# A change to a kernel

A Trainium2 kernel in raw Bass. Each change is traced through the code before it is run; then its result is given, and at the end why.

## The inputs

From the reference program:

~~~python
D_MODEL = 1024
BATCH = 1
SEQ = 256
DEPTH = 2
N_EVEN = (DEPTH + 1) // 2
N_ODD = DEPTH // 2
MLA_HEADS = 8
MLA_Q_RANK = 384
MLA_KV_RANK = 256
MLA_NOPE = 64
MLA_ROPE = 32
MLA_V = 64
MLA_QK = MLA_NOPE + MLA_ROPE
Q_BLOCK = 128
RET_HEADS = 8
RET_DK = 64
RET_DV = 64
RET_CHUNK = 128
RET_DECAY_BASE = 5.0
GLA_HEADS = 4
GLA_DK = 128
GLA_DV = 256
GLA_GATE_RANK = 16
GLA_TAU = 16.0
GLA_CHUNK = 64
D_FF = 2816
CONV_W = 3
ROPE_THETA = 10000.0
EPS = 1e-6
EVEN_SPLIT = (MLA_Q_RANK, MLA_KV_RANK, MLA_ROPE,
              RET_HEADS * RET_DK, RET_HEADS * RET_DK, RET_HEADS * RET_DV, RET_HEADS * RET_DV)
EVEN_IN = MLA_Q_RANK + MLA_KV_RANK + MLA_ROPE + 2 * RET_HEADS * RET_DK + 2 * RET_HEADS * RET_DV
EVEN_OUT = MLA_HEADS * MLA_V + RET_HEADS * RET_DV
ODD_SPLIT = (GLA_HEADS * GLA_DK, GLA_HEADS * GLA_DK, GLA_HEADS * GLA_DV, GLA_HEADS * GLA_DV,
             GLA_GATE_RANK, GLA_GATE_RANK)
ODD_OUT = GLA_HEADS * GLA_DV
GRID_W = 64
CTX_LEN = 256
ATT_HEADS = 8
def setup_inputs(seed=0):
    out = dict(first_inputs(seed))
    for name, value in second_inputs(seed + 1).items():
        if name != "x":
            out[name + "_2"] = value
    return out
def setup_inputs(seed=0):
    import zlib
    import numpy as np
    out = dict(_drawn_inputs(seed))
    spreads = {}
    factors = {'mla_q_norm': 8.0,
     'mla_kv_norm': 8.0,
     'mla_q_head_norm': 8.0,
     'mla_k_head_norm': 8.0,
     'ret_out_norm': 4.107,
     'gla_b_gate_fwd': 3.365,
     'gla_b_gate_bwd': 3.527,
     'gla_out_norm': 3.943,
     'ffn_conv_b': 3.226,
     'norm1_g_2': 7.67,
     'norm2_g_2': 5.42,
     'conv_b_2': 64.0,
     'attn_sink_2': 8.0,
     'g_att_2': 8.0,
     'g_ml_2': 8.0,
     'b_router_2': 6.631,
     'final_g_2': 7.998}
    for name, (base, spread) in spreads.items():
        noise = np.random.default_rng([zlib.crc32(name.encode()), seed]).standard_normal(out[name].shape)
        drawn = base * np.exp(spread * noise) if base else spread * noise
        out[name] = jnp.asarray(drawn.astype(out[name].dtype))
    for name, factor in factors.items():
        out[name] = (out[name] * factor).astype(out[name].dtype)
    return out
~~~

## The kernel

This version passes the check below. Parts that the changes do not touch are left out, as marked.

~~~python
from collections import namedtuple
from contextlib import ExitStack
import numpy as np
import concourse.bass as bass
from concourse import mybir
from concourse.alu_op_type import AluOpType as ALU
ACT = mybir.ActivationFunctionType
AX = mybir.AxisListType
F32 = mybir.dt.float32
I32 = mybir.dt.int32
F32R = mybir.dt.float32r
BF16 = mybir.dt.bfloat16
P = 128
T = 256
TT = T // P
D = 1024
# ... lines 17 to 21 left out
MH, MQK, MNOPE, MROPE, MV = 8, 96, 64, 32, 64
CQ, CKV = 384, 256
EVEN = dict(cq=0, ckv=384, kr=640, rq=672, rk=1184, rv=1696, rg=2208, end=2720)
ODD = dict(q=0, k=512, v=1024, r=2048, gf=3072, gb=3088, end=3104)
RH, RD = 8, 64
GH, GK, GV, GC, GR, TAU = 4, 128, 256, 64, 16, 16.0
AH, AG, AD = 8, 2, 64
LH, LK, LV = 4, 64, 128
CAP = 15.0
# ... lines 31 to 36 left out
COLS = {}
# ... lines 38 to 85 left out
NORM = {"even": ONE, "ffn0": ONE, "odd": ONE, "ffn1": ONE, "n1_0": [(1, q) for q in range(4)] + ONE,
# ... lines 87 to 138 left out
class Lane:
    def __init__(self, engine, sig, name):
        self.engine, self.sig, self.order, self.steps, self.told = engine, sig, sig(name), 0, {}
    def step(self, ins):
# ... lines 143 to 148 stand in the diff
        self.engine.wait_ge(self.sig(name), self.told[name])
    def wait(self, name, n):
        self.engine.wait_ge(self.sig(name), n)
def build(nc, A, out):
    ctx = ExitStack()
    with ctx:
# ... lines 155 to 157 left out
        def sig(name):
            if name not in sems:
                sems[name] = ctx.enter_context(nc.semaphore(name))
            return sems[name]
        def sb_twice(name, shape):
            at = -(-nc.sbuf_base // 32) * 32
# ... lines 164 to 171 left out
        temp = sb("temp", [P, 1024])
# ... lines 173 to 176 left out
        stat = sb("stat", [P, 96])
        passes = sb("passes", [P, 2], I32)
        ps = ctx.enter_context(nc.psum_tensor("ps", [P, 8, 512], F32))
# ... lines 180 to 196 left out
        pe_ = area(areaA, 0, TT, EVEN["end"])
# ... lines 198 to 202 left out
        mix0 = area(areaB, 4096, TT, D)
        cT = area(areaB, 6144, 5, T)
        relp, relm = area(areaA, 10560, TT, T), area(areaB, 7424, TT, T)
# ... lines 206 to 209 left out
        decay = area(extra_f, 0, RH, TT, T)
        sdec = area(areaB, 0, 2, 2, TT * T)
        roT, rsq = area(areaB, 2048, 2, T), area(areaB, 2560, 2, TT * 2, RD)
# ... lines 213 to 219 left out
        gqk = area(areaA, 6208, 8, T)
        la = area(areaA, 8256, 2, TT, 512)
        gaT = area(areaA, 10880, T)
        kdT = area(areaB, 0, 2, TT, 512)
# ... lines 224 to 229 left out
        gst = [area(extra_f, 1536 * i, 2, 3, GV) for i in range(2)]
# ... lines 231 to 233 left out
        mix2 = area(areaA, 7184, 4, D)
# ... lines 235 to 245 left out
        lw = [area(hflat, 2048, 4, T), area(areaB, 3072, 4, T)]
# ... lines 247 to 263 left out
        before, slots = moe_const[:, 0:P], moe_const[:, P:2 * P]
# ... lines 265 to 271 left out
        lden = stat[:, 84:92].rearrange("p (k t d) -> p k t d", k=2, t=TT)
        bank_full = [sig(f"bank{b}_full") for b in range(8)]
        bank_free = [sig(f"bank{b}_free") for b in range(8)]
        slot_full = [sig(f"slot{s}_full") for s in range(SLOTS)]
        chunk_used = sig("chunk_used")
        uses, bank_uses, turn = {}, [0] * 8, [0, 6]
# ... lines 278 to 284 left out
        STILES = {0: [2, 3, 0, 1], 1: [2, 3]}
        def lsteps(l):
            return [(sq, x, d) for sq in range(2 - l) for x in range(LH) for d in range(2)]
# ... lines 288 to 290 left out
        mla_p, mla_pT = area(hflat, 0, 3, T), area(hflat, 768, 3, T)
        Half = namedtuple("Half", "unit pair tile keys ctx")
        def halves(l):
            own = [Half(j, j, t, 4, False) for j in range(4) for t in range(2)]
            return own if l else own + [Half(4 + j, j, 2 + t, 2, True) for j in range(4) for t in range(2)]
        pair_p = area(hflat, 2048, 4, 2 * T)
# ... lines 297 to 302 stand in the diff
                if bank is None:
# ... lines 304 to 309 left out
                if u.nth:
                    pe.wait_ge(bank_free[bank], u.nth)
# ... lines 312 to 449 left out
            def transpose_mix(l, f, tiles, bank=None):
                tag, n = f"mix{l}", 4 * l + len(tiles)
                pe.wait_ge(sig("mix_att" if f < 4 else "mix_ready"), n)
# ... lines 453 to 456 left out
            def ffn(tag, wa, wb, wd, halves, early=lambda: None, each=lambda m: None):
# ... lines 458 to 484 left out
                for c in range(KF // 2):
# ... lines 486 to 492 left out
                    order = [(kk, x) for x in every for kk in range(2)] if tail else [(kk, x) for kk in range(2) for x in every]
                    pe.wait_ge(sig("hidden_ready"), hidden[0] + 2 * c + (2 if tail else 1))
                    for n, (kk, m0) in enumerate(order):
# ... lines 496 to 498 left out
                        if halves == 1:
                            key, at, last = m0 // 2, (m0 % 2) * T, m0 % 2 == 1
                        else:
                            key, at, last = m0, 0, True
# ... lines 503 to 518 left out
            def attend_mla():
                def scores(n):
                    t, x = MLA[n]
                    u = take("mla", "s", n, bank=n % 2)
                    if n == 0:
                        keep_warm(u, 16)
                        pe.wait_ge(sig("mla_qT"), 4)
# ... lines 526 to 532 stand in the diff
                    full(m, u)
                def pv(n):
# ... lines 535 to 541 stand in the diff
                    if hd == 7:
# ... lines 543 to 565 left out
            def attend_pairs(l):
                hv = halves(l)
# ... lines 568 to 583 left out
                            full(mm(ps[:, us[hd].bank, c0:c0 + P], ident, wmask[:, w.tile, c0:c0 + P], False, True), us[hd])
# ... lines 585 to 599 stand in the diff
                            m = mm(ps[64 * hd:64 * hd + 64, u.bank, 0:T],
                                   p2[:, k + (2 if w.ctx else 0), 640 + 64 * (w.pair // 2):704 + 64 * (w.pair // 2)],
# ... lines 602 to 608 stand in the diff
                    full(m, u)
                scores(0)
                scores(1)
                for n in range(len(hv)):
# ... lines 613 to 697 left out
            def ret_scores(p):
# ... lines 699 to 703 left out
                for s in range(TT):
                    for hd in range(2):
                        b0 = RD * hd
                        m = mm(ps[:, us[hd].bank, s * T:(s + 1) * T], rT[b0:b0 + RD, 4 + p, s * P:(s + 1) * P],
                               rT[b0:b0 + RD, p, :])
                        if s == TT - 1:
                            full(m, us[hd])
# ... lines 711 to 717 stand in the diff
                        m = mm(ps[RD * hd:RD * hd + RD, u.bank, 0:T], pe_[:, s, a:a + RD],
                               sdec[:, p % 2, hd, s * T:(s + 1) * T], s == 0, s == TT - 1)
# ... lines 720 to 774 left out
            def gla_b(n):
                x, d = n // 2, n % 2
                u = take("gla_b", n)
                v = ps[:, u.bank, :].rearrange("p (w a c) -> p w a c", w=2, a=TT)
                for t in range(TT):
# ... lines 780 to 786 stand in the diff
                    mm(ps[:, u.bank, t * GV:(t + 1) * GV], gA[:, x % 2, t, :],
                       po[:, t, ODD["v"] + x * GV:ODD["v"] + (x + 1) * GV], True, False)
                    for c, d in ((0, 1), (1, 1), (1, 0)) if t == 0 else ((2, 0), (3, 0), (2, 1)):
                        b0 = GC * (c % 2)
                        m = mm(ps[b0:b0 + GC, u.bank, t * GV:(t + 1) * GV], gqkx[x % 2][:, d, 0, c * GC:(c + 1) * GC],
# ... lines 792 to 821 left out
            for n in range(2 * GH):
# ... lines 823 to 837 left out
                pe.wait_ge(sig("gla_qk"), n + 1)
# ... lines 839 to 852 left out
            for l in range(2):
# ... lines 854 to 911 left out
                steps = lsteps(l)
                def row_max(n):
                    sq, x, d = steps[n]
# ... lines 915 to 930 left out
                for n, (sq, x, d) in enumerate(steps):
# ... lines 932 to 935 left out
                        transpose_mix(l, f, mixed, bank=1 + 2 * (f % 2))
# ... lines 937 to 943 stand in the diff
                        for i in tiles:
                            m = mm(ps[:, u.bank, t * 129:t * 129 + 129], lp[n % 2][:, i, t * P:(t + 1) * P],
                                   vaug[:, STILES[sq][i], x, :], i == tiles[0], i == tiles[-1])
# ... lines 947 to 1024 left out
            for b in range(4):
                if bank_uses[b]:
                    pe.wait_ge(bank_free[b], bank_uses[b])
# ... lines 1028 to 1102 left out
        def _(sp):
# ... lines 1104 to 1108 left out
            for n, (src, view, _, _) in enumerate(chunks):
# ... lines 1110 to 1112 left out
                sp.dma_start(view, A["stream"][at:end].rearrange("(p n) -> p n", p=P)).then_inc(slot_full[n % SLOTS], 16)
# ... lines 1114 to 1138 left out
        def _(pool):
# ... lines 1140 to 1151 left out
            pool.dma_start(areaB[:, 7424:7936], C[:, CST["relm"]:CST["relm"] + 512]).then_inc(sig("even_loaded"), 16)
# ... lines 1153 to 1159 left out
            def split_hidden(n, src, hi, lo):
# ... lines 1161 to 1163 left out
                pool.tensor_tensor(lo, src, hi.bitcast(F32), ALU.subtract).then_inc(sig("hidden_ready"), 1)
# ... lines 1165 to 1205 left out
        def look(engine, *key):
            u = uses[key]
            engine.wait_ge(bank_full[u.bank], u.nth + 1)
            return u
        def free(lane, ins, u, name=None):
            ins.then_inc(bank_free[u.bank], 1)
            lane.engine.wait_ge(bank_free[u.bank], u.nth + 1)
            if name:
                lane.engine.sem_inc(sig(name), 1)
        def evacuate(lane, copy, ahead, first, last, tag, c0, c1, tiles, mine, dst, name):
# ... lines 1216 to 1223 left out
            lane.engine.sem_inc(sig(name), 1)
# ... lines 1225 to 1231 left out
        def pv_done(engine, n):
# ... lines 1233 to 1235 left out
            else:
                engine.wait_ge(sig("att_pv"), sum(1 for i in MLA[:n + 1] if i[1] < 7))
        @block.scalar
        def _(act):
            L = Lane(act, sig, "act_step")
            def copy(dst, src):
                return act.activation(dst, src, ACT.Copy)
            added = [0]
            def squares(tag, a=0, b=None):
                steps = NORM[tag]
# ... lines 1246 to 1269 left out
            def rstd(v, n):
                L.step(act.activation(v, v, ACT.Sqrt, bias=eps, scale=1.0 / n))
            def attend_mla():
                for n, (t, hd) in enumerate(MLA):
                    L.wait("att_m", n + 1)
# ... lines 1275 to 1286 stand in the diff
                        free(L, copy(rT[:, 4 * g:4 * g + 4, t * P:(t + 1) * P],
                                     ps[:, u.bank, :].rearrange("p (a b) -> p a b", a=4)), u, "ret_T")
                    fill(1)
            def attend_pairs(l):
                hv = halves(l)
                def copy_pT(n):
# ... lines 1293 to 1314 stand in the diff
                        hi_upto(first_split[f"out{l}"] + n - 1)
                copy_pT(len(hv) - 1)
# ... lines 1317 to 1334 left out
            def pairs_hi(tag, fps, gain):
                for fp in fps:
# ... lines 1337 to 1341 left out
                    for f in (2 * fp, 2 * fp + 1):
                        L.tell(act.activation(h_hi[:, 0, f, :], ps[:, u.bank, (f % 2) * T:(f % 2 + 1) * T], ACT.Copy,
                                              scale=gain(f)), "mixT_hi")
            def mixT_hi(l, fs):
                nh = 2 - l
                for f in fs:
                    u = look(act, f"mix{l}", "mixT", f)
                    L.tell(act.activation(h_hi[:, 0:nh, f, :],
                                          ps[:, u.bank, 0:nh * T].rearrange("p (a b) -> p a b", a=nh), ACT.Copy,
                                          scale=mix_gain(l, f)), "mixT_hi")
# ... lines 1352 to 1418 left out
            L.wait("heads_sumsq", 1)
# ... lines 1420 to 1429 left out
            L.wait("heads_sumsq", 2)
# ... lines 1431 to 1450 left out
            for p in range(4):
                u = look(act, "ret_b", p)
                if p >= 2:
                    L.wait("heads_sumsq", 1 + p)
# ... lines 1455 to 1460 left out
                L.wait("heads_sumsq", 3 + p)
# ... lines 1462 to 1506 left out
            def gla_ex(n):
                u = look(act, "gla_b", n)
# ... lines 1509 to 1516 stand in the diff
                    L.step(act.activation(temp[:, 0:GV], ps[:, u.bank, t * GV:(t + 1) * GV], ACT.Square,
                                          accum_out=stat[:, 4 * t + x:4 * t + x + 1]))
# ... lines 1519 to 1555 left out
            L.wait("gla_kdT", 4)
# ... lines 1557 to 1563 stand in the diff
                    gla_ex(n + 2)
# ... lines 1565 to 1577 left out
            for l in range(2):
# ... lines 1579 to 1586 left out
                for g in range(4):
                    ins = act.activation(gates[0:4, g, :], ps[32 * g:32 * g + 4, u.bank, :], ACT.Tanh,
                                         bias=cols[0:4, COLS["b_gates"] + 4 * l + g:COLS["b_gates"] + 4 * l + g + 1],
                                         scale=1.0 / CAP)
# ... lines 1591 to 1622 left out
                lc = temp[:, 672:736].rearrange("p (t w d h) -> p t w d h", t=4, w=2, d=2)
                steps, tiles = lsteps(l), range(4) if l == 0 else range(TT)
                def exponentials(n):
                    sq, x, d = steps[n]
# ... lines 1627 to 1654 stand in the diff
                        exponentials(n + 1)
                    else:
# ... lines 1657 to 1666 stand in the diff
                    if l == 0 and n in (6, 7):
                        mix_att((2 * n - 12, 2 * n - 11))
                    if l == 0 and n in MIX_AT:
                        mixT_hi(l, [MIX_AT.index(n)])
# ... lines 1671 to 1676 stand in the diff
                act.sem_inc(sig("merge_rstd"), 1)
                if l == 1:
                    mix_att(tiles)
# ... lines 1680 to 1706 left out
            def turned(i, n):
                act.wait_ge(sig("moe_turn"), i * (NE * NP) + (n + 1))
                act.wait_ge(sig("moe_hidden"), i * (NE * NP) + (n + 1))
                act.activation(mturn[:, n % 2, :], ps[:, 3, 0:NM], ACT.Copy).then_inc(sig("moe_turned"), 1)
            def expert_hi(i, n):
# ... lines 1712 to 1714 left out
                copy(ring_hi[:, (moe["split"] + n) % HIS, :], ring[:, s, :]).then_inc(sig("weights_hi"), 1)
            def expert_out(e, a):
                act.activation(yexp[0][:, 512 * a:512 * a + 512], ps[:, 2 + a, :], ACT.Copy,
                               scale=wcur[:, e % 2:e % 2 + 1]).then_inc(sig("yexp_hi"), 1)
# ... lines 1719 to 1759 left out
        def _(dve):
            L = Lane(dve, sig, "dve_step")
            S, TTN, TS, STT = L.step, dve.tensor_tensor, dve.tensor_scalar, dve.scalar_tensor_tensor
            def copy(dst, src):
                return dve.tensor_copy(dst, src)
            def bc(v, axis, shape):
                return v.unsqueeze(axis).broadcast_to(shape)
# ... lines 1767 to 1803 left out
            def rope(x1, x2, y1, y2, c, s, t1, t2, c2=None, s2=None):
# ... lines 1805 to 1809 left out
                S(TTN(y2, y2, t1, ALU.add))
            def attend_mla():
# ... lines 1812 to 1823 stand in the diff
                                bc(stat[:, 48 + a:56 + a], 2, [P, 8, 64]), ALU.mult), u, "heads_mix")
                score_max(0)
                score_max(1)
                for n in range(len(MLA)):
                    if n + 2 < len(MLA):
                        score_max(n + 2)
# ... lines 1830 to 1840 stand in the diff
                output(len(MLA) - 1)
            def attend_pairs(l):
                hv = halves(l)
                def score_max(n):
                    w, i = hv[n], 2 * n
                    for hd in range(2):
# ... lines 1847 to 1879 stand in the diff
                score_max(1)
                for n in range(len(hv)):
                    copy_pT(n)
                    if n + 2 < len(hv):
# ... lines 1884 to 1999 left out
            dve.sem_inc(sig("heads_sumsq"), 1)
# ... lines 2001 to 2015 left out
            dve.sem_inc(sig("heads_sumsq"), 1)
# ... lines 2017 to 2031 left out
            for n in range(6):
                if n < 4:
                    for hd in range(2):
                        u = look(dve, "ret_s", n, hd)
# ... lines 2036 to 2044 stand in the diff
                    p = n - 1
                    if n == 4:
# ... lines 2047 to 2062 stand in the diff
                for m in range(KD):
                    lo_upto(first_split[tag] + min(m // 2 + 3, 4))
# ... lines 2065 to 2080 left out
            def modulate(i):
                if i < len(MOD_COLUMNS):
# ... lines 2083 to 2087 left out
                    for a in range(2):
                        for x in range(1 if l == 1 and c >= 8 else 2):
                            S(dve.tensor_tensor_reduce(out=temp[:, :], in0=chunk[1][:, a * D:(a + 1) * D], in1=cond_rows[:, x, :],
                                                       scale=1.0, scalar=0.0, op0=ALU.mult, op1=ALU.add,
                                                       accum_out=mods[:, l, 2 * c + a, x:x + 1]))
# ... lines 2093 to 2132 left out
            norm(1, lambda hf, k: col("mix_odd", k), split=True)
            S(dve.memset(gA, 0.0))
# ... lines 2135 to 2151 stand in the diff
            lo_upto(j + 6)
            u = look(dve, "gla_g", 0)
            free(L, copy(gaT[0:2 * GR, :], ps[0:2 * GR, u.bank, 0:T]), u, "gla_gT")
# ... lines 2155 to 2166 left out
            lo_upto(j + 13)
            part_copy("odd_in", po, 5, ODD["v"], ODD["v"] + 512)
# ... lines 2169 to 2175 stand in the diff
            gla_qk(1)
            lo_upto(j + 14)
            part_copy("odd_in", po, 6, ODD["v"] + 512, ODD["v"] + 512 + 512)
            dve.sem_inc(sig("proj_dve"), 1)
            L.wait("part_act", PARTS["odd_act"] + 5)
            def gla_out(x):
# ... lines 2182 to 2188 stand in the diff
                L.wait("gla_st0", n + 1)
                for i in (1, 2):
                    c = i if d == 0 else 3 - i
                    last = c * GC + GC - 1 if d == 0 else c * GC
                    u, at = look(dve, "gla_st", n, i % 2), GV * (i // 2)
                    ins = STT(out=s[:, d, i, :], in0=s[:, d, i - 1, :], scalar=gex[:, n % 2, 0, last:last + 1],
                              in1=ps[:, u.bank, at:at + GV], op0=ALU.mult, op1=ALU.add)
                    free(L, ins, u, "gla_states" if i == 2 else None)
                u = look(dve, "gla_A", n)
                for t in range(TT):
# ... lines 2199 to 2207 stand in the diff
                    gla_qk(n + 2)
                if n == 6:
# ... lines 2210 to 2219 left out
            for l in range(2):
# ... lines 2221 to 2292 left out
                lc = temp[:, 672:736].rearrange("p (t w d h) -> p t w d h", t=4, w=2, d=2)
                em = temp[:, 736:800].rearrange("p (t w d h) -> p t w d h", t=4, w=2, d=2)
                steps = lsteps(l)
                def exponents(n):
# ... lines 2297 to 2313 stand in the diff
                        u = look(dve, "ls", l, sq, x, i)
# ... lines 2315 to 2325 stand in the diff
                    os = [ps[:, u.bank, 0:2 * (LV + 1)].rearrange("p (t c) -> p t c", t=2) for u in us]
                    r = lden[:, k % 2, :, :]
                    L.wait("lden", 16 * l + 2 * k + 2)
                    S(TTN(r, r, em[:, 2 * sq:2 * sq + 2, 1, :, x], ALU.max))
                    S(dve.reciprocal(r, r))
                    dst = mix2[:, 2 * sq:2 * sq + 2, 512 + x * LV:512 + (x + 1) * LV]
                    free(L, TTN(dst, os[0][:, :, 0:LV], bc(r[:, :, 0], 2, [P, TT, LV]), ALU.mult), us[0])
                    for t in range(TT):
# ... lines 2334 to 2342 stand in the diff
                        exponents(n + 1)
                    weights(n)
# ... lines 2345 to 2381 left out
                if l == 0:
                    lo_upto(first_split["ffn2"] + 2)
                    for m in range(CPE):
# ... lines 2385 to 2390 left out
                        dve.wait_ge(bank_free[ug.bank], ug.nth + 1)
# ... lines 2392 to 2436 left out
            dve.sem_inc(bank_free[u.bank], 1)
# ... lines 2438 to 2459 left out
            def gathered_share(dst, bank):
                copy(wcur[:, dst:dst + 1], ps[:, bank, T:T + 1]).then_inc(sig("wcur"), 1)
                copy(put_back[:, dst, :], ps[:, bank, 0:T]).then_inc(sig("wcur"), 1)
# ... lines 2463 to 2476 left out
            with dve.Fori(0, n_passes) as i:
# ... lines 2478 to 2484 left out
                for p, (e, c) in enumerate(EXPERT_ORDER):
# ... lines 2486 to 2490 left out
                    if c == 2 and e == NE - 1:
                        r_ = rank.rearrange("p t e -> p (t e)")
                        TS(r_, r_, -float(P), None, ALU.add).then_inc(sig("rank"), 1)
# ... lines 2494 to 2539 left out
    I = {k: _np.asarray(v) for k, v in inputs.items()}
# ... lines 2541 to 2578 left out
~~~

## The check

Each version is built for the chip and then run in the instruction-level simulator with its race detector on. The run must end, and the outputs must be finite and agree with the reference within bounds. A version can fail by a data race, a semaphore race, a deadlock, NaN or inf, wrong values, a read of memory that it has not written, or a refusal by the build. The simulator fills memory that was never written with NaN and refuses most reads of bytes that still belong to an earlier tile.

## Change 1, to the kernel above

~~~diff
--- before.py
+++ after.py
@@ -143,6 +143,16 @@
         ins.then_inc(self.order, 1)
         self.steps += 1
         self.engine.wait_ge(self.order, self.steps)
+    def go(self, ins):
+        ins.then_inc(self.order, 1)
+        self.steps += 1
+    def settle(self, but=0):
+        self.engine.wait_ge(self.order, self.steps - but)
+    def send(self, ins, name):
+        ins.then_inc(self.sig(name), 1)
+        self.told[name] = self.told.get(name, 0) + 1
+    def sent(self, name):
+        self.engine.wait_ge(self.sig(name), self.told[name])
     def tell(self, ins, name):
         ins.then_inc(self.sig(name), 1)
         self.told[name] = self.told.get(name, 0) + 1
@@ -297,6 +307,17 @@
         pair_pT = area(extra_f, 0, 2, 2, 4, T)
         pair_oT = area(temp, 0, 2, T)
         pair_neg, pair_den, pair_sink, pair_r, pair_max = (area(temp, 512 + 32 * i, 32) for i in range(5))
+        def leave(ins, u):
+            ins.then_inc(bank_free[u.bank], 1)
+        def left(engine, *key):
+            u = uses[key]
+            engine.wait_ge(bank_free[u.bank], u.nth + 1)
+        def weighted(engine, l, n):
+            sq, x, d = lsteps(l)[n]
+            if d == 0:
+                engine.wait_ge(sig("lweights"), 8 * l + n // 2 + 1)
+            else:
+                left(engine, "ls", l, sq, x, len(STILES[sq]) // 2 - 1)
         @block.tensor
         def _(pe):
             def take(*key, bank=None):
@@ -526,7 +547,7 @@
                         pe.wait_ge(sig("mla_kT"), 4)
                     full(mm(ps[:, u.bank, 0:T], qT[0:MQK, x, t * P:(t + 1) * P], kT[0:MQK, x, :]), u)
                 def turn_p(n):
-                    pe.wait_ge(sig("att_p"), n + 1)
+                    left(pe, "mla", "s", n)
                     u = take("mla", "pT", n, bank=3)
                     for k in range(TT):
                         m = pe.transpose(ps[:, u.bank, k * P:(k + 1) * P], mla_p[:, n % 3, k * P:(k + 1) * P], ident)
@@ -535,7 +556,7 @@
                     t, hd = MLA[n]
                     if hd == 0:
                         attend_mla.o = take("mla", "o", t, bank=4 + t % 2)
-                    pe.wait_ge(sig("att_pT"), n + 1)
+                    left(pe, "mla", "pT", n)
                     for k in range(TT):
                         m = mm(ps[:, attend_mla.o.bank, hd * 64:hd * 64 + 64], mla_pT[:, n % 3, k * P:(k + 1) * P],
                                kv[:, k, hd, MNOPE:], k == 0, k == TT - 1)
@@ -585,15 +606,15 @@
                 def turn_p(n):
                     for hd in range(2):
                         u = take("pair", l, "pT", n, hd, bank=4 + hd)
-                        pe.wait_ge(sig("pair_p"), 32 * l + 2 * n + hd + 1)
+                        left(pe, "pair", l, "s", n, hd)
                         for k in range(hv[n].keys):
                             m = pe.transpose(ps[:, u.bank, k * P:(k + 1) * P],
                                              pair_p[:, 2 * (n % 2) + hd, k * P:(k + 1) * P], ident)
                         full(m, u)
                 def pv(j):
                     w = hv[2 * j]
-                    pe.wait_ge(sig("pair_pT_dve"), 16 * l + 2 * j + 2)
-                    pe.wait_ge(sig("pair_pT_act"), 16 * l + 2 * j + 2)
+                    for hd in range(2):
+                        left(pe, "pair", l, "pT", 2 * j + 1, hd)
                     u = take("pair", l, "o", j, bank=6)
                     for k in range(w.keys):
                         for hd in range(2):
@@ -602,7 +623,7 @@
                                    pair_pT[:, j % 2, hd, k, :], k == 0, k == w.keys - 1)
                     full(m, u)
                 def back(j):
-                    pe.wait_ge(sig("pair_oT"), 8 * l + j + 1)
+                    left(pe, "pair", l, "o", j)
                     u = take("pair", l, "b", j, bank=7)
                     for t in range(TT):
                         m = pe.transpose(ps[:, u.bank, t * P:(t + 1) * P], pair_oT[:, j % 2, t * P:(t + 1) * P], ident)
@@ -711,7 +732,8 @@
             def ret_pv(p):
                 u = take("ret_o", p, bank=4)
                 keep_warm(u, 4)
-                pe.wait_ge(sig("ret_sdec"), 2 * p + 2)
+                for hd in range(2):
+                    left(pe, "ret_s", p, hd)
                 for s in range(TT):
                     for hd in range(2):
                         a = EVEN["rv"] + RD * (2 * p + hd)
@@ -780,7 +802,7 @@
                     m = mm(v[:, :, t, :], la[:, d, t, x * P:(x + 1) * P], glam[:, 3 * d:3 * d + 2, :])
                 full(m, u)
             def gla_o(x):
-                pe.wait_ge(sig("gla_Am"), 2 * x + 2)
+                left(pe, "gla_A", 2 * x + 1)
                 pe.wait_ge(sig("gla_states"), 2 * x + 2)
                 u = take("gla_o", x)
                 for t in range(TT):
@@ -937,7 +959,7 @@
                     u = take("lo", l, n, bank=6 + n % 2)
                     if n == 0:
                         keep_warm(u, 12)
-                    pe.wait_ge(sig("lweights"), 16 * l + n + 1)
+                    weighted(pe, l, n)
                     for t in range(TT):
                         tiles = [i for i, s in enumerate(STILES[sq])
                                  if s // 2 != sq or (s % 2 <= t if d == 0 else s % 2 >= t)]
@@ -1275,12 +1297,12 @@
                     if n >= 3:
                         look(act, "mla", "pT", n - 3)
                     u = look(act, "mla", "s", n)
-                    free(L, act.activation(mla_p[:, n % 3, :], ps[:, u.bank, 0:T], ACT.Exp, bias=stat[:, n:n + 1],
-                                           scale=MQK ** -0.5, accum_out=stat[:, 16 + n:17 + n]), u, "att_p")
+                    leave(act.activation(mla_p[:, n % 3, :], ps[:, u.bank, 0:T], ACT.Exp, bias=stat[:, n:n + 1],
+                                         scale=MQK ** -0.5, accum_out=stat[:, 16 + n:17 + n]), u)
                     if n % 2:
                         x = n // 2
                         L.wait("ret_e", x + 1)
-                        L.tell(act.activation(decay[:, x, :, :], decay[:, x, :, :], ACT.Exp), "ret_d")
+                        L.send(act.activation(decay[:, x, :, :], decay[:, x, :, :], ACT.Exp), "ret_d")
                     if n - 1 in RET_AT:
                         t, g = divmod(RET_AT.index(n - 1), 2)
                         u = look(act, "ret_T", t, g)
@@ -1293,22 +1315,22 @@
                     u, j = look(act, "pair", l, "pT", n, 1), n // 2
                     if j >= 2:
                         look(act, "pair", l, "o", j - 2)
-                    free(L, copy(pair_pT[:, j % 2, 1, 0:hv[n].keys, (n % 2) * P:(n % 2 + 1) * P],
-                                 ps[:, u.bank, 0:hv[n].keys * P].rearrange("p (k c) -> p k c", c=P)), u, "pair_pT_act")
+                    leave(copy(pair_pT[:, j % 2, 1, 0:hv[n].keys, (n % 2) * P:(n % 2 + 1) * P],
+                               ps[:, u.bank, 0:hv[n].keys * P].rearrange("p (k c) -> p k c", c=P)), u)
                 for n, w in enumerate(hv):
                     L.wait("pair_m", 16 * l + n + 1)
                     for hd in range(2):
                         if n >= 2:
                             look(act, "pair", l, "pT", n - 2, hd)
                         u, i = look(act, "pair", l, "s", n, hd), 2 * n + hd
-                        free(L, act.activation(pair_p[:, 2 * (n % 2) + hd, 0:w.keys * P], ps[:, u.bank, 0:w.keys * P],
-                                               ACT.Exp, bias=pair_neg[:, i:i + 1], scale=AD ** -0.5,
-                                               accum_out=pair_den[:, i:i + 1]), u, "pair_p")
+                        leave(act.activation(pair_p[:, 2 * (n % 2) + hd, 0:w.keys * P], ps[:, u.bank, 0:w.keys * P],
+                                             ACT.Exp, bias=pair_neg[:, i:i + 1], scale=AD ** -0.5,
+                                             accum_out=pair_den[:, i:i + 1]), u)
                     if n % 2:
                         j = n // 2
                         L.wait("pair_sink", 8 * l + j + 1)
                         v = pair_sink[:, 4 * j:4 * j + 4]
-                        L.tell(act.activation(v, v, ACT.Exp), "pair_esink")
+                        L.send(act.activation(v, v, ACT.Exp), "pair_esink")
                     if n:
                         copy_pT(n - 1)
                     if n in (2, 3):
@@ -1509,8 +1531,8 @@
                 if n >= 2:
                     L.wait("gla_states", n - 1)
                 e = gex[:, n % 2, :, :]
-                L.step(act.activation(e[:, 0:2, :], ps[:, u.bank, :].rearrange("p (a b) -> p a b", a=2), ACT.Exp))
-                free(L, act.activation(e[:, 2, :], ps[:, u.bank, T:2 * T], ACT.Exp, scale=-1.0), u, "gla_ex")
+                L.go(act.activation(e[:, 0:2, :], ps[:, u.bank, :].rearrange("p (a b) -> p a b", a=2), ACT.Exp))
+                leave(act.activation(e[:, 2, :], ps[:, u.bank, T:2 * T], ACT.Exp, scale=-1.0), u)
             def gla_sq(x):
                 u = look(act, "gla_o", x)
                 for t in range(TT):
@@ -1557,7 +1579,7 @@
             for n in range(2 * GH):
                 x, d = n // 2, n % 2
                 u = look(act, "gla_st", n, 0)
-                L.tell(copy(gst[x % 2][:, d, 0, :], ps[:, u.bank, 0:GV]), "gla_st0")
+                L.send(copy(gst[x % 2][:, d, 0, :], ps[:, u.bank, 0:GV]), "gla_st0")
                 if n and d == 0:
                     gla_sq(x - 1)
                 if n + 2 < 2 * GH:
@@ -1627,28 +1649,30 @@
                     ns = len(STILES[sq])
                     L.wait("lw", 16 * l + n + 1)
                     own = lw[n % 2][:, ns - 2:ns, :]
-                    L.step(act.activation(own, own, ACT.Exp, scale=-1.0))
                     u = uses["lm", l, n]
-                    for i in range(ns - 2):
-                        L.step(act.activation(lw[n % 2][:, i, :], ps[:, u.bank, 0:T], ACT.Exp,
-                                              bias=lc[:, STILES[sq][i], 0, d, x:x + 1], scale=-1.0))
-                    act.sem_inc(bank_free[u.bank], 1)
-                    act.sem_inc(sig("lexp"), 1)
+                    if ns > 2:
+                        for i in range(ns - 2):
+                            L.go(act.activation(lw[n % 2][:, i, :], ps[:, u.bank, 0:T], ACT.Exp,
+                                                bias=lc[:, STILES[sq][i], 0, d, x:x + 1], scale=-1.0))
+                    leave(act.activation(own, own, ACT.Exp, scale=-1.0), u)
                 def sum_att(t):
                     L.wait("att_out", 4 * l + t + 1)
-                    L.step(act.activation(temp[:, 128:640], mix2[:, t, 0:512], ACT.Square,
+                    L.settle()
+                    L.go(act.activation(temp[:, 128:640], mix2[:, t, 0:512], ACT.Square,
                                           accum_out=stat[:, 16 + t:17 + t]))
                 def sum_ml(k):
                     sq, x, _ = steps[2 * k]
-                    L.wait("ml_out", 8 * l + k + 1)
+                    left(act, "lo", l, 2 * k + 1)
+                    L.settle()
                     for t in (2 * sq, 2 * sq + 1):
-                        L.step(act.activation(temp[:, 128:256], mix2[:, t, 512 + x * LV:512 + (x + 1) * LV], ACT.Square,
-                                              accum_out=stat[:, 4 * t + x:4 * t + x + 1]))
+                        at = 128 + 128 * (t % 2)
+                        L.go(act.activation(temp[:, at:at + 128], mix2[:, t, 512 + x * LV:512 + (x + 1) * LV], ACT.Square,
+                                            accum_out=stat[:, 4 * t + x:4 * t + x + 1]))
                 def mix_att(ts):
                     L.wait("merge_ready", l + 1)
                     for t in ts:
                         v = mix2[:, t, 0:512]
-                        L.tell(act.activation(v, v, ACT.Copy, scale=stat[:, 16 + t:17 + t]), "mix_att")
+                        L.send(act.activation(v, v, ACT.Copy, scale=stat[:, 16 + t:17 + t]), "mix_att")
                 exponentials(0)
                 for n, (sq, x, d) in enumerate(steps):
                     if n + 1 < len(steps):
@@ -1657,10 +1681,11 @@
                         preload(ACT.Sqrt)
                     u = look(act, "lo", l, n)
                     o = ps[:, u.bank, 0:2 * (LV + 1)].rearrange("p (t c) -> p t c", t=2)
-                    L.tell(act.activation(lden[:, (n // 2) % 2, :, d], o[:, :, LV], ACT.Abs), "lden")
+                    L.send(act.activation(lden[:, (n // 2) % 2, :, d], o[:, :, LV], ACT.Abs), "lden")
                     if n < len(tiles):
                         sum_att(n)
                     if l == 0 and n == 4:
+                        L.settle()
                         rstd(stat[:, 16:20], 512)
                         act.sem_inc(sig("merge_rstd"), 1)
                         preload(ACT.Exp)
@@ -1671,6 +1696,7 @@
                     if n >= 2 and n % 2 == 0:
                         sum_ml(n // 2 - 1)
                 sum_ml(len(steps) // 2 - 1)
+                L.settle()
                 rstd(stat[:, 0:16], LV)
                 if l == 1:
                     rstd(stat[:, 16:20], 512)
@@ -1812,12 +1838,12 @@
                 def score_max(n):
                     u = look(dve, "mla", "s", n)
                     S(dve.tensor_reduce(stat[:, 64 + n:65 + n], ps[:, u.bank, 0:T], AX.X, ALU.max))
-                    L.tell(TS(stat[:, n:n + 1], stat[:, 64 + n:65 + n], -MQK ** -0.5, None, ALU.mult), "att_m")
+                    L.send(TS(stat[:, n:n + 1], stat[:, 64 + n:65 + n], -MQK ** -0.5, None, ALU.mult), "att_m")
                 def output(n):
                     t = MLA[n][0]
                     a = n - 7
                     u = look(dve, "mla", "o", t)
-                    L.wait("att_p", n + 1)
+                    left(dve, "mla", "s", n)
                     S(dve.reciprocal(stat[:, 48 + a:56 + a], stat[:, 16 + a:24 + a]))
                     free(L, TTN(mix0[:, t, 0:512].rearrange("p (a b) -> p a b", a=8),
                                 ps[:, u.bank, :].rearrange("p (a b) -> p a b", a=8),
@@ -1830,11 +1856,11 @@
                     u = look(dve, "mla", "pT", n)
                     if n >= 3:
                         pv_done(dve, n - 3)
-                    free(L, copy(mla_pT[:, n % 3, :], ps[:, u.bank, 0:T]), u, "att_pT")
+                    leave(copy(mla_pT[:, n % 3, :], ps[:, u.bank, 0:T]), u)
                     if n % 2 == 0:
                         x = n // 2
                         S(TS(decay[:, x, :, :], relp, u16[:, x:x + 1], None, ALU.mult))
-                        L.tell(STT(out=decay[:, x, :, :], in0=relm, scalar=u16[:, 8 + x:9 + x],
+                        L.send(STT(out=decay[:, x, :, :], in0=relm, scalar=u16[:, 8 + x:9 + x],
                                    in1=decay[:, x, :, :], op0=ALU.mult, op1=ALU.add), "ret_e")
                     if n and MLA[n - 1][1] == 7:
                         output(n - 1)
@@ -1847,33 +1873,36 @@
                         u = look(dve, "pair", l, "s", n, hd)
                     S(dve.tensor_reduce(pair_max[:, i:i + 2], ps[:, u.bank - 1:u.bank + 1, 0:w.keys * P], AX.X, ALU.max))
                     a = ROWS["sink"] + 8 * l + 2 * w.pair
-                    L.tell(STT(out=pair_neg[:, i:i + 2], in0=pair_max[:, i:i + 2], scalar=-AD ** -0.5,
+                    L.send(STT(out=pair_neg[:, i:i + 2], in0=pair_max[:, i:i + 2], scalar=-AD ** -0.5,
                                in1=rows[:, a:a + 2], op0=ALU.mult, op1=ALU.min), "pair_m")
                     if n % 2:
                         sl = slice(i - 2, i + 2)
-                        L.tell(TTN(pair_sink[:, sl].rearrange("p (t h) -> p t h", t=2),
+                        L.sent("pair_m")
+                        L.send(TTN(pair_sink[:, sl].rearrange("p (t h) -> p t h", t=2),
                                    pair_neg[:, sl].rearrange("p (t h) -> p t h", t=2),
                                    bc(rows[:, a:a + 2], 1, [P, 2, 2]), ALU.subtract), "pair_sink")
                 def copy_pT(n):
                     u, j = look(dve, "pair", l, "pT", n, 0), n // 2
                     if j >= 2:
                         look(dve, "pair", l, "o", j - 2)
-                    free(L, copy(pair_pT[:, j % 2, 0, 0:hv[n].keys, (n % 2) * P:(n % 2 + 1) * P],
-                                 ps[:, u.bank, 0:hv[n].keys * P].rearrange("p (k c) -> p k c", c=P)), u, "pair_pT_dve")
+                    leave(copy(pair_pT[:, j % 2, 0, 0:hv[n].keys, (n % 2) * P:(n % 2 + 1) * P],
+                               ps[:, u.bank, 0:hv[n].keys * P].rearrange("p (k c) -> p k c", c=P)), u)
                 def heads(j):
                     u = look(dve, "pair", l, "o", j)
-                    free(L, copy(pair_oT[:, j % 2, :], ps[:, u.bank, 0:T]), u, "pair_oT")
+                    leave(copy(pair_oT[:, j % 2, :], ps[:, u.bank, 0:T]), u)
                     sl = slice(4 * j, 4 * j + 4)
                     L.wait("pair_esink", 8 * l + j + 1)
                     S(TTN(pair_den[:, sl], pair_den[:, sl], pair_sink[:, sl], ALU.add))
-                    S(dve.reciprocal(pair_r[:, sl], pair_den[:, sl]))
+                    L.go(dve.reciprocal(pair_r[:, sl], pair_den[:, sl]))
                 def output(j):
                     u, w = look(dve, "pair", l, "b", j), hv[2 * j]
                     dst = mix2[:, w.tile:w.tile + 2, P * w.pair:P * w.pair + P].rearrange("p t (h c) -> p t h c", h=2)
-                    free(L, TTN(dst, ps[:, u.bank, 0:T].rearrange("p (t h c) -> p t h c", t=2, h=2),
-                                bc(pair_r[:, 4 * j:4 * j + 4].rearrange("p (t h) -> p t h", t=2), 3, [P, 2, 2, 64]),
-                                ALU.mult), u)
+                    L.settle()
+                    leave(TTN(dst, ps[:, u.bank, 0:T].rearrange("p (t h c) -> p t h c", t=2, h=2),
+                              bc(pair_r[:, 4 * j:4 * j + 4].rearrange("p (t h) -> p t h", t=2), 3, [P, 2, 2, 64]),
+                              ALU.mult), u)
                     if j % 4 == 3:
+                        left(dve, "pair", l, "b", j)
                         for _ in range(2):
                             dve.sem_inc(sig("att_out"), 1)
                 score_max(0)
@@ -2036,9 +2065,9 @@
                         L.wait("ret_d", 2 * n + hd + 1)
                         if n >= 2:
                             look(dve, "ret_o", n - 2)
-                        free(L, STT(out=sdec[:, n % 2, hd, :], in0=ps[:, u.bank, :], scalar=RD ** -0.5,
-                                    in1=decay[:, 2 * n + hd, :, :].rearrange("p a b -> p (a b)"), op0=ALU.mult,
-                                    op1=ALU.mult), u, "ret_sdec")
+                        leave(STT(out=sdec[:, n % 2, hd, :], in0=ps[:, u.bank, :], scalar=RD ** -0.5,
+                                  in1=decay[:, 2 * n + hd, :, :].rearrange("p a b -> p (a b)"), op0=ALU.mult,
+                                  op1=ALU.mult), u)
                 if n == 3:
                     pairs_lo("even", (0, 1), lambda f: None)
                 if 1 <= n <= 4:
@@ -2047,16 +2076,15 @@
                         lo_upto(first_split["even_out"] + 1)
                     u = look(dve, "ret_b", p)
                     L.wait("heads_sq", 3 + p)
-                    S(dve.tensor_reduce(stat[:, 4 * p:4 * p + 4], rsq[:, p % 2, :, :], AX.X, ALU.add))
-                    dve.sem_inc(sig("heads_sumsq"), 1)
+                    L.send(dve.tensor_reduce(stat[:, 4 * p:4 * p + 4], rsq[:, p % 2, :, :], AX.X, ALU.add), "heads_sumsq")
                     a = EVEN["rg"] + P * p
-                    free(L, TTN(mix0[:, :, 512 + P * p:640 + P * p], ps[:, u.bank, 0:T].rearrange("p (a b) -> p a b", a=2),
-                                pe_[:, :, a:a + P], ALU.mult), u)
+                    leave(TTN(mix0[:, :, 512 + P * p:640 + P * p], ps[:, u.bank, 0:T].rearrange("p (a b) -> p a b", a=2),
+                              pe_[:, :, a:a + P], ALU.mult), u)
                 if n >= 2:
                     p = n - 2
                     inverted("heads_rstd", 4 + p, stat[:, 4 * p:4 * p + 4])
                     v = mix0[:, :, 512 + P * p:640 + P * p].rearrange("p t (h c) -> p t h c", h=2)
-                    L.tell(TTN(v, v, bc(stat[:, 4 * p:4 * p + 4].rearrange("p (t h) -> p t h", t=TT), 3, [P, TT, 2, RD]),
+                    L.send(TTN(v, v, bc(stat[:, 4 * p:4 * p + 4].rearrange("p (t h) -> p t h", t=TT), 3, [P, TT, 2, RD]),
                                ALU.mult), "heads_mix")
             pairs_lo("even", (2, 3), lambda f: col("ret_g", f - 4))
             def add_out(tag, after):
@@ -2135,17 +2163,17 @@
             S(dve.memset(gaT[2 * GR:2 * GR + 1, :], 1.0))
             def gla_qk(n):
                 x, d = n // 2, n % 2
-                L.wait("gla_ex", n + 1)
+                left(dve, "gla_b", n)
                 e, y = gex[:, n % 2, :, :], gqkx[x % 2][:, d, :, :]
-                S(TTN(y[:, 0:2, :], bc(gqk[:, x, :], 1, [P, 2, T]), e[:, 0:2, :], ALU.mult))
-                L.tell(TTN(y[:, 2, :], gqk[:, 4 + x, :], e[:, 2, :], ALU.mult), "gla_qk")
+                L.go(TTN(y[:, 0:2, :], bc(gqk[:, x, :], 1, [P, 2, T]), e[:, 0:2, :], ALU.mult))
+                L.send(TTN(y[:, 2, :], gqk[:, 4 + x, :], e[:, 2, :], ALU.mult), "gla_qk")
             def gla_scale(g):
                 L.wait("heads_rstd", 8 + g)
                 v = stat[:, 0:8].rearrange("p (t x) -> p t x", t=TT)[:, :, 2 * g:2 * g + 2]
                 S(dve.reciprocal(v, v))
                 for t in range(TT):
                     y = po[:, t, 512 * g:512 * g + 512].rearrange("p (a b) -> p a b", a=2)
-                    L.tell(TTN(y, y, bc(stat[:, 4 * t + 2 * g:4 * t + 2 * g + 2], 2, [P, 2, GV]), ALU.mult),
+                    L.send(TTN(y, y, bc(stat[:, 4 * t + 2 * g:4 * t + 2 * g + 2], 2, [P, 2, GV]), ALU.mult),
                            "heads_mix")
             lo_upto(j + 4)
             part_copy("odd_in", po, 0, ODD["k"], ODD["k"] + 512)
@@ -2169,7 +2197,7 @@
             L.wait("part_act", PARTS["odd_act"] + 1)
             for i in range(4):
                 L.wait("gla_kd", i + 1)
-                L.tell(TTN(kdT[:, i // 2, i % 2, :], temp[:, 512 * (i % 2):512 * (i % 2) + 512],
+                L.send(TTN(kdT[:, i // 2, i % 2, :], temp[:, 512 * (i % 2):512 * (i % 2) + 512],
                            po[:, i % 2, ODD["k"]:ODD["k"] + 512], ALU.mult), "gla_kdT")
             L.wait("gla_kT", 2)
             gla_qk(0)
@@ -2182,7 +2210,7 @@
                 u = look(dve, "gla_o", x)
                 L.wait("heads_sq", 7 + x)
                 y, r = (po[:, :, a + x * GV:a + (x + 1) * GV] for a in (0, ODD["r"]))
-                free(L, TTN(y, ps[:, u.bank, :].rearrange("p (a b) -> p a b", a=2), r, ALU.mult), u)
+                leave(TTN(y, ps[:, u.bank, :].rearrange("p (a b) -> p a b", a=2), r, ALU.mult), u)
             for n in range(2 * GH):
                 x, d = n // 2, n % 2
                 s = gst[x % 2]
@@ -2199,9 +2227,9 @@
                     ins = dve.copy_predicated(gA[:, x % 2, t, :], glamask[:, d, :].bitcast(I32),
                                               ps[:, u.bank, t * P:(t + 1) * P])
                     if t == 0:
-                        S(ins)
+                        L.go(ins)
                     else:
-                        free(L, ins, u, "gla_Am")
+                        leave(ins, u)
                 if n and d == 0:
                     gla_out(x - 1)
                 if n + 2 < 2 * GH:
@@ -2297,17 +2325,19 @@
                     sq, x, d = steps[n]
                     ns = len(STILES[sq])
                     u = look(dve, "lm", l, n)
+                    if n >= 2:
+                        weighted(dve, l, n - 2)
                     for i in range(2):
                         a = ns - 2 + i
                         ins = STT(out=lw[n % 2][:, a, :], in0=ps[:, u.bank, 0:T], scalar=lc[:, STILES[sq][a], 0, d, x:x + 1],
                                   in1=lmask[:, d, i, :], op0=ALU.subtract, op1=ALU.max)
                         if i == 0:
-                            S(ins)
+                            L.go(ins)
                         else:
-                            L.tell(ins, "lw")
+                            L.send(ins, "lw")
                 def weights(n):
                     sq, x, d = steps[n]
-                    L.wait("lexp", 16 * l + n + 1)
+                    left(dve, "lm", l, n)
                     if n >= 2:
                         look(dve, "lo", l, n - 2)
                     for i in range(len(STILES[sq]) // 2):
@@ -2315,11 +2345,12 @@
                         dst = lp[n % 2][:, 2 * i:2 * i + 2, :].rearrange("p a b -> p (a b)")
                         w = lw[n % 2][:, 2 * i:2 * i + 2, :].rearrange("p a b -> p (a b)")
                         ins = STT(out=dst, in0=ps[:, u.bank, :], scalar=LK ** -0.5, in1=w, op0=ALU.mult, op1=ALU.mult)
-                        if d == 0:
-                            S(ins)
+                        if d == 1:
+                            leave(ins, u)
+                        elif i < len(STILES[sq]) // 2 - 1:
+                            L.go(ins)
                         else:
-                            free(L, ins, u)
-                    dve.sem_inc(sig("lweights"), 1)
+                            L.send(ins, "lweights")
                 def heads_out(k):
                     sq, x, _ = steps[2 * k]
                     us = [uses["lo", l, 2 * k + d] for d in range(2)]
@@ -2334,9 +2365,9 @@
                         ins = STT(out=dst[:, t, :], in0=os[1][:, t, 0:LV], scalar=r[:, t, 1:2], in1=dst[:, t, :],
                                   op0=ALU.mult, op1=ALU.add)
                         if t == 0:
-                            S(ins)
+                            L.go(ins)
                         else:
-                            free(L, ins, us[1], "ml_out")
+                            leave(ins, us[1])
                 exponents(0)
                 for n in range(len(steps)):
                     if n + 1 < len(steps):
~~~

### Trace

1. Hunks in order.
- Lane gains `go`/`settle` (order counter) and `send`/`sent` (named semaphore); `leave`, `left`, `weighted` are added over `bank_free` and `lweights`.
- PE: waits on att_p, att_pT, pair_p, pair_pT_*, pair_oT, ret_sdec, gla_Am become `left`; lo waits `weighted`.
- ACT: MLA and pair exps, `copy_pT`, `gla_ex`, gla_st0, `exponentials` (own exp last, carrying the bank release), `sum_att`, `sum_ml` (scratch 128:256 or 256:384), mix_att, lden, `settle` before rstd.
- DVE: `score_max`, `output`, `copy_pT`, `heads`, ret sdec, heads_sumsq, mix0, gla_qk/scale/out, kdT, gA, `exponents` (new wait), `weights`, `heads_out`.

2. Helpers. `left` waits `bank_free[u.bank] >= u.nth + 1`, the wait that `free` already makes. Could a later use's increment satisfy it early? Use nth+1 starts on PE only after `pe.wait_ge(bank_free[bank], u.nth)`, so one bank's increments are ordered and the count cannot reach nth+1 before this release. A key is looked up at build time; the PE block comes first and each key names a PE product that the awaited data was made from.

3. MLA. n=0: PE writes s in bank 0, DVE sends att_m, ACT exp releases bank 0, and `turn_p(0)` waits bank_free for that use. n=3: mla_p slot 0 is rewritten after `look(act, "mla", "pT", n - 3)`. mla_pT slot n%3 keeps `pv_done(dve, n - 3)`. `output(7)` reads stat columns 16..23 from eight exps on two alternating banks, but waits on one. Are the other seven finished? PE `turn_p` waited for each release before its transpose, and DVE looked at those transposes. Closed without leaning on ACT order.

4. Pairs. `turn_p` waits per hd on the s bank, released by ACT after DVE's maximum (`L.wait("pair_m", ...)`). `pv(j)` waits both pT banks at use 2j+1; for j=0 that is n=1, and the counter of the same bank includes n=0. Banks 4 (DVE copy) and 5 (ACT copy) each get one release per use. pair_sink reads four pair_neg columns, two written just before: `L.sent("pair_m")` waits for this lane's cumulative count, which spans l=0 and l=1, so the wait includes that write. `heads` issues the reciprocal by `go`; `output` runs `L.settle()` before reading pair_r. pair_den is complete because the o bank came from PE after `turn_p` waited for both exps. At j=3 and 7, `left(dve, "pair", l, "b", j)` precedes the att_out increments; the four outputs share bank 7, so the earlier ones were released too.

5. Retention. n=0..3 writes sdec[n%2] for two heads and releases each ret_s bank; PE waits both. heads_sumsq moves to the reduction's completion: two earlier sem_inc plus p+1, so ACT's `3 + p` matches for p=0 and p=3. mix0 is left unawaited at step n-1 and read in place at step n. Is that a stale same-engine read? The Trainium skill warns that the VectorE flush does not make such a read safe without a semaphore. `inverted("heads_rstd", ...)` stands between; its body is left out. A wait on a later VectorE step implies the earlier one, as that queue is strict FIFO; the count of heads_rstd alone covers the reduction but not the multiply. At n=2..4 further tensor work and ret_s waits also intervene. What remains rests on the unshown `inverted`, whose printed counterpart in `gla_scale` uses `S(dve.reciprocal(v, v))`.

6. GLA. `gla_ex(n)` runs two exps, the second releasing gla_b; ACT is strict FIFO, so `left(dve, "gla_b", n)` covers both. gex[n%2] is rewritten after gla_states reaches n-1, past gla_qk(n-2)'s reads on DVE. gA: t=0 by `go`, t=1 releases; n=2x and 2x+1 write the same gA block, with `free` waits of the STT chain between. PE waits for use 2x+1, later in the same queue. `gla_out` leaves y; `gla_scale` puts an awaited `S(dve.reciprocal(v, v))` before reading y. kdT and gla_st0 keep their counts; ACT still waits for gla_kdT 4 before reusing temp.

7. mLSTM counters. l=0 has 16 steps, 8 with d=0; l=1 has 8 steps, 4 with d=0. lweights is sent once per d=0 step: n=0 waits 1, n=14 waits 8, l=1 n=0 waits 8+0+1=9. For d=1 the last ls bank is released by the last STT: i=1 with four tiles, i=0 with two (`STILES[1]`). With one pair and d=0, i=0 is already last, so `send` runs.

8. lw reuse. n=2: `exponents(2)` rewrites lw[0] after `weighted(dve, l, 0)`, so weights(0) has read it. ACT rewrites its tiles after lw reaches n+1. Is a tile missing when `weights` proceeds on the lm release? The own exp is issued last and FIFO order puts the `go` exps before it; both ns=4 and ns=2 end in one release. DVE's own lm reads end before lw is incremented, so no same-bank overlap arises. Deadlock: `exponents(n+1)` waits only for weights(n-1), issued earlier on DVE; `left(dve, "lm", l, n)` stands exactly where lexp stood.

9. Sums. `sum_ml(k)` waits for lo use 2k+1, released by the last STT of `heads_out`; the t=0 STT precedes it in FIFO. The two squares use disjoint scratch and stat columns; each next group begins with `L.settle()`. At l=0 n=4 all four sum_att are settled before rstd, and `L.settle()` stands before the final rstd. lden slot k%2 is rewritten after lo n+4 exists, which needs the bank 6 release in heads_out(k+1), after heads_out(k)'s reads. In-place mix_att is followed by PE's mix_att wait.

10. Weighing. No certain fault was met. Counts, banks and slot reuse agree. The riskiest new access is DVE and PE consuming several unawaited writes on one later release, worst in lw, closed by `leave(act.activation(own, ...), u)` issued last on a FIFO queue; the in-place mix0 read rests on the unshown `inverted`. The forecast is that the check is passed, with a data race as the residual risk.

Verdict before the run: it passes the check (chance of passing: 83 in 100).

### Result

The version passed the check. It also gave the right result on a Trainium2 chip.

## Why change 1 passed

A near version failed with a data race:

~~~text
RaceCondition: Single-core race (core 0)
READ(stat) without proper synchronization with prior op WRITE(stat) which is Activation instruction #542, but this READ is only synchronized with Activation instructions through #541.
Prior Instruction I-20324 : ACT Activation wait:S[act_step]>=74 out=[dt.float32@temp_set+128:[[1024, 128], [1, 512]], dt.float32@stat_set+19:[[96, 128], [1, 1]]] in=[dt.float32@areaA_set+10256:[[11280, 128], [1, 512]], 0, 1, 0] func=ActivationFunctionType.Square  update:S[act_step]++1
[cut]
~~~

From that version to this one:

~~~diff
--- before.py
+++ after.py
@@ -1686,4 +1686,5 @@
                         sum_att(n)
                     if l == 0 and n == 4:
+                        L.settle()
                         rstd(stat[:, 16:20], 512)
                         act.sem_inc(sig("merge_rstd"), 1)
@@ -1696,4 +1697,5 @@
                         sum_ml(n // 2 - 1)
                 sum_ml(len(steps) // 2 - 1)
+                L.settle()
                 rstd(stat[:, 0:16], LV)
                 if l == 1:
~~~

The easiest place to break is the ScalarE statistics. `sum_att` now uses `L.go`, so each square that accumulates into `stat[:, 16 + t:17 + t]` is issued with no wait behind it. At l=0, `sum_att(3)` runs at n=3. No `sum_ml` falls at n=3, and at n=4 `sum_ml(1)` comes after the `rstd`. Between the two, the `exponentials(5)` and `lden` instructions do not wait on `act_step`. Only `L.settle()` under `if l == 0 and n == 4:` waits for the square.

The near version lacks that line. Its message names a Square that writes `stat_set+19` from `areaA_set+10256`: column 16 + 3, and mix2 tile 3 at 7184 + 3 * 1024. That is `sum_att(3)`. The read is ordered through instruction #541 but not #542, so no wait before the reader covers this square; the settle inside `sum_att(3)` stands before the square and cannot. The reader is not printed; it is likely `rstd(stat[:, 16:20], 512)`.

The second hunk guards `rstd(stat[:, 0:16], LV)` after the last `sum_ml` in the same way; its absence alone is not run.

The rule comes from the message: issue order on ScalarE does not order an accumulator write before a later read. The Trainium skill's VectorE page supports it, having measured a stale ScalarE accumulator output in the next op's scale.

The trace in hindsight. The forecast was right. Step 9 decided it: "all four sum_att are settled before rstd" and the settle before the last rstd are the two lines the near version lacks. Step 10 ranked lw as riskiest, while the failing neighbour lay in step 9's place.

Step 8 is false in "waits only for weights(n-1)": `exponents(n+1)` also runs `look(dve, "lm", l, n)` for its own step, a wait on PE's bank_full.

Step 5's in-place mix0 read rested on the unshown body of `inverted`; the pass settles that doubt for the simulator, and the chip run gave the right result. Step 5 is false in "At n=2..4 further tensor work and ret_s waits also intervene": the `ret_s` looks stand under `if n < 4:`, so at n=4 no `ret_s` wait does. Step 3's columns 16..23 follow from `a = n - 7`; that `output` runs at n=7 rests on the left-out `MLA` order.

The counts in step 7 hold: 16 and 8 steps, with lweights waits of 1, 8 and 9.

To carry over. When a per-instruction wait is replaced by a deferred `settle`, list each reader of the deferred results, accumulator columns included, and find a wait between the last write and that reader, even on the same engine.
